# A change to a kernel

A Trainium2 kernel in raw Bass for eight cores. Each change is traced through the code before it is run; then its result is given, and at the end why.

## The inputs

From the reference program:

~~~python
D_MODEL = 1024
BATCH = 8
SEQ = 2048
DEPTH = 2
CHUNK = 64
N_MIXERS = 2
N_ATTN_LAYERS = (DEPTH + 1) // 2
N_LRU_LAYERS = DEPTH // 2
N_HEADS = 16
HEAD_DIM = D_MODEL // N_HEADS
LEFT_CHUNKS = 8
BAND_CHUNKS = LEFT_CHUNKS + 1
MAX_REL_DIST = 128
LRU_WIDTH = D_MODEL
LRU_BLOCKS = 16
LRU_BLOCK_W = LRU_WIDTH // LRU_BLOCKS
LRU_C = 8.0
CONV_WIDTH = 4
D_FF = 2816
NORM_EPS = 1e-6
MASK_VALUE = -1e30
kernel_name = "hybrid_chunked_attn_rglru_macaron"
def setup_inputs(seed: int = 0) -> dict:
    key = jax.random.key(seed)
    ks = jax.random.split(key, 24)
    na, nl = N_ATTN_LAYERS, N_LRU_LAYERS
    u = jax.random.uniform(ks[20], (nl, LRU_WIDTH), jnp.float32, minval=0.9, maxval=0.999)
    s_lam = u ** (1.0 / LRU_C)
    lam = jnp.log(s_lam) - jnp.log1p(-s_lam)
    return {
        "x": _normal(ks[0], (BATCH, SEQ, D_MODEL), 1.0),
        "norm_ffn_pre": 1.0 + _normal(ks[1], (DEPTH, D_MODEL), 0.1),
        "ffn_pre_w_in": _normal(ks[2], (DEPTH, D_MODEL, 2 * D_FF), D_MODEL ** -0.5),
        "ffn_pre_w_out": _normal(ks[3], (DEPTH, D_FF, D_MODEL), D_FF ** -0.5),
        "norm_mix": 1.0 + _normal(ks[4], (DEPTH, D_MODEL), 0.1),
        "norm_ffn_post": 1.0 + _normal(ks[5], (DEPTH, D_MODEL), 0.1),
        "ffn_post_w_in": _normal(ks[6], (DEPTH, D_MODEL, 2 * D_FF), D_MODEL ** -0.5),
        "ffn_post_w_out": _normal(ks[7], (DEPTH, D_FF, D_MODEL), D_FF ** -0.5),
        "attn_w_in": _normal(ks[8], (na, D_MODEL, 3 * D_MODEL), D_MODEL ** -0.5),
        "attn_q_gain": 1.0 + _normal(ks[9], (na, HEAD_DIM), 0.1),
        "attn_k_gain": 1.0 + _normal(ks[10], (na, HEAD_DIM), 0.1),
        "attn_rel_bias": _normal(ks[11], (na, N_HEADS, 2 * MAX_REL_DIST + 1), 0.5),
        "attn_w_out": _normal(ks[12], (na, D_MODEL, D_MODEL), D_MODEL ** -0.5),
        "lru_w_in": _normal(ks[13], (nl, D_MODEL, 2 * LRU_WIDTH), D_MODEL ** -0.5),
        "lru_conv_w": _normal(ks[14], (nl, CONV_WIDTH, LRU_WIDTH), CONV_WIDTH ** -0.5),
        "lru_conv_b": _normal(ks[15], (nl, LRU_WIDTH), 0.02),
        "lru_w_a": _normal(ks[16], (nl, LRU_BLOCKS, LRU_BLOCK_W, LRU_BLOCK_W), LRU_BLOCK_W ** -0.5),
        "lru_b_a": _normal(ks[17], (nl, LRU_WIDTH), 0.1),
        "lru_w_x": _normal(ks[18], (nl, LRU_BLOCKS, LRU_BLOCK_W, LRU_BLOCK_W), LRU_BLOCK_W ** -0.5),
        "lru_b_x": _normal(ks[19], (nl, LRU_WIDTH), 0.1),
        "lru_lambda": lam,
        "lru_w_out": _normal(ks[21], (nl, LRU_WIDTH, D_MODEL), LRU_WIDTH ** -0.5),
    }
~~~

## The kernel

This version passes the check below. Parts that the changes do not touch are left out, as marked.

~~~python
import contextlib
import numpy as np
import concourse.bass as bass
import concourse.mybir as mybir
from concourse.bass_utils import run_bass_kernel_spmd
F32 = mybir.dt.float32
BF16 = mybir.dt.bfloat16
AF = mybir.ActivationFunctionType
ALU = mybir.AluOpType
D = 1024
SEQ = 2048
NB = 8
NCH = 8
NT = 4
TT = 512
DFF = 2816
NF = 22
EPS = 1e-6
NHEAD = 16
GROUPS = [5, 5, 4, 4, 4]
GMAX = 5
ENGS = ("pe", "act", "dve", "pool", "sp")
class T:
    __slots__ = ("name", "last_w", "readers")
    def __init__(self, name=""):
        self.name = name
        self.last_w = None
        self.readers = []
class Op:
    __slots__ = ("eng", "fn", "idx", "deps", "needs_inc", "inc_val", "is_dma", "dma_sem_id", "dma_val")
    def __init__(self, eng, fn, is_dma=False):
        self.eng = eng
        self.fn = fn
        self.idx = -1
        self.deps = []
        self.needs_inc = False
        self.inc_val = 0
        self.is_dma = is_dma
        self.dma_sem_id = None
        self.dma_val = 0
class Prog:
    def __init__(self):
        self.ops = {e: [] for e in ENGS}
        self.pending = {e: [] for e in ENGS}
        self.dma_counts = []
    def new_dma_sem(self):
        self.dma_counts.append(0)
        return len(self.dma_counts) - 1
# ... lines 49 to 58 left out
        self.pending[op.eng] = []
# ... lines 60 to 73 left out
    def op(self, eng, fn, reads=(), writes=(), extra=()):
        self.pending[eng].extend(extra)
        return self._add(Op(eng, fn), list(reads), list(writes))
    def dma(self, eng, fn, sem_id, reads=(), writes=(), extra=()):
        op = Op(eng, fn, is_dma=True)
        op.dma_sem_id = sem_id
        self.dma_counts[sem_id] += 16
        op.dma_val = self.dma_counts[sem_id]
        self.pending[eng].extend(extra)
        return self._add(op, list(reads), list(writes))
    def barrier(self, engs=("pe", "act", "dve")):
        lasts = [self.ops[e][-1] for e in engs if self.ops[e]]
        for e in engs:
            self.pending[e].extend(lasts)
    def emit(self, nc, final_wait_ops=()):
# ... lines 89 to 100 left out
        with contextlib.ExitStack() as st:
            esem = {e: st.enter_context(nc.semaphore("s_" + e)) for e in ENGS}
            dsem = [st.enter_context(nc.semaphore("d_%d" % i)) for i in range(nd)]
            block = st.enter_context(nc.Block())
            def run(e, eng):
                waited_e = {x: 0 for x in ENGS}
                waited_d = [0] * nd
                for op in self.ops[e]:
                    waits = []
                    for d in op.deps:
# ... lines 111 to 114 left out
                        else:
                            if d.eng == e and e == "pe":
                                continue
                            if waited_e[d.eng] < d.inc_val:
                                waits.append((esem[d.eng], d.inc_val))
                                waited_e[d.eng] = d.inc_val
                    best = {}
                    for sem, val in waits:
                        k = id(sem)
                        if k not in best or best[k][1] < val:
                            best[k] = (sem, val)
                    waits = list(best.values())
                    embed = None
                    if waits and not op.is_dma:
                        embed = waits.pop()
                    for sem, val in waits:
                        eng.wait_ge(sem, val)
                    ins = op.fn(eng)
                    if embed is not None:
# ... lines 134 to 144 left out
            def _(eng):
                run("sp", eng)
            @block.tensor
            def _(eng):
                run("pe", eng)
            @block.scalar
            def _(eng):
                run("act", eng)
            @block.vector
            def _(eng):
                run("dve", eng)
            @block.gpsimd
            def _(eng):
                run("pool", eng)
CV_GAIN = 0
CV_QG = 48
CV_KG = 49
CV_CW = 50
CV_CB = 82
CV_BA = 90
CV_BX = 98
CV_LAM = 106
CV_C = 114
NCV = 130
DC_NEGC = 64
NDC = 80
class Builder:
    def __init__(self, n_sub=6):
        self.n_sub = n_sub
        self.nc = bass.Bass("TRN2", target_bir_lowering=False)
        self.P = Prog()
# ... lines 176 to 186 left out
        self.lwout_d = dt("lru_wout", [D, D], F32, kind="ExternalInput").ap()
# ... lines 188 to 190 left out
        self.arena_t = nc.alloc_sbuf_tensor("arena", [128, nbytes // 2], BF16)
        self.arena_bytes = nbytes
        self.off = 0
        self.pall = nc.alloc_psum_tensor("ps", [128, 8 * 512], F32)
        self.psum = [self.pall[:, i * 512:(i + 1) * 512] for i in range(8)]
        self.ps_t = [T("ps%d" % i) for i in range(8)]
        self.xT = self.alloc([128, NCH, SEQ], F32)
        self.x_t = [[T() for _ in range(NT)] for _ in range(NCH)]
        self.hT = self.alloc([128, NCH, SEQ], BF16)
        self.h_t = [[T() for _ in range(NT)] for _ in range(NCH)]
# ... lines 201 to 203 left out
        self.dc_t = T("dc")
# ... lines 205 to 207 left out
        self.rs2 = self.alloc([128, 2 * TT], F32)
        self.rs = [self.rs2[:, 0:TT], self.rs2[:, TT:2 * TT]]
        self.rs_t = [T(), T()]
# ... lines 211 to 215 left out
        self.WAflat = self.alloc([128, 3 * 3072], BF16)
        self.WA = [self.WAflat[:, i * 3072:(i + 1) * 3072] for i in range(3)]
        self.WA_t = [T() for _ in range(3)]
        self.WA_sem = [self.P.new_dma_sem() for _ in range(3)]
        self.NWB = 2 * GMAX
        self.WBflat = self.alloc([128, self.NWB * 1024], BF16)
        self.WBall = self.WBflat.rearrange("p (a b) -> p a b", a=self.NWB)
        self.WB_t = [T() for _ in range(self.NWB)]
        self.WB_sem = [self.P.new_dma_sem() for _ in range(self.NWB)]
        self.bias_sem = self.P.new_dma_sem()
        self.norm_done = set()
        self.arena_base = self.off
        self.sem_c = self.P.new_dma_sem()
        self.sem_x = [self.P.new_dma_sem() for _ in range(NCH)]
        self.sem_o = self.P.new_dma_sem()
        self.sem_misc = self.P.new_dma_sem()
        self.wa_cnt = 0
        self.out_ops = []
    def alloc(self, shape, dtype):
        esz = 4 if dtype == F32 else 2
        n = 1
        for s in shape[1:]:
            n *= s
        nb = n * esz
        off = self.off
        self.off = (off + nb + 63) // 64 * 64
        assert self.off <= self.arena_bytes, ("SBUF overflow", self.off, self.arena_bytes)
        v = self.arena_t[:, off // 2: off // 2 + nb // 2]
        if dtype == F32:
            v = v.bitcast(F32)
        if len(shape) == 3:
            v = v.rearrange("p (a b) -> p a b", a=shape[1])
        elif len(shape) == 4:
            v = v.rearrange("p (a b c) -> p a b c", a=shape[1], b=shape[2])
        return v
    def phase_begin(self):
        self.off = self.arena_base
        if getattr(self, "pre_norm_lasts", None):
            self.phase_lasts = self.pre_norm_lasts
            self.pre_norm_lasts = None
        else:
            self.phase_lasts = [self.P.ops[e][-1] for e in ("pe", "act", "dve") if self.P.ops[e]]
        for e in ("pe", "act", "dve"):
            self.P.pending[e].extend(self.phase_lasts)
    def mm(self, bank, out_ap, lhsT, rhs, start, stop, reads):
        self.P.op("pe", lambda e: e.matmul(out_ap, lhsT, rhs, start=start, stop=stop),
                  reads=reads, writes=[self.ps_t[bank]])
    def act(self, out, in_, func, reads, writes, scale=None, bias=None):
        kw = {}
        if scale is not None:
            kw["scale"] = scale
        if bias is not None:
            kw["bias"] = bias
        self.P.op("act", lambda e: e.activation(out=out, in_=in_, func=func, **kw), reads=reads, writes=writes)
    def stt(self, out, in0, scalar, in1, op0, op1, reads, writes):
        self.P.op("dve", lambda e: e.scalar_tensor_tensor(out=out, in0=in0, scalar=scalar, in1=in1, op0=op0, op1=op1),
                  reads=reads, writes=writes)
    def tt(self, out, in0, in1, op, reads, writes, eng="dve"):
        self.P.op(eng, lambda e: e.tensor_tensor(out=out, in0=in0, in1=in1, op=op), reads=reads, writes=writes)
    def ts(self, out, in0, s1, s2, op0, op1, reads, writes, eng="dve"):
        if op1 is None:
            self.P.op(eng, lambda e: e.tensor_scalar(out=out, in0=in0, scalar1=s1, scalar2=None, op0=op0),
                      reads=reads, writes=writes)
        else:
            self.P.op(eng, lambda e: e.tensor_scalar(out=out, in0=in0, scalar1=s1, scalar2=s2, op0=op0, op1=op1),
                      reads=reads, writes=writes)
    def cvcol(self, c, n=1):
        return self.cv[:, c:c + n]
    def dccol(self, c, n=1):
        return self.dc[:, c:c + n]
    def init(self):
        P = self.P
# ... lines 288 to 302 left out
        wr = [self.dc_t]
# ... lines 304 to 307 left out
        cl = self.dc[:, 8:16]
# ... lines 309 to 312 left out
        self.act(s0, s0, AF.Exp, rd, wr, scale=-1.0)
# ... lines 314 to 322 left out
        self.ts(self.dc[:, 16:24], cl, 0.5, None, ALU.mult, None, rd, wr)
        self.ts(self.dc[:, 24:32], self.cvcol(CV_BA, 8), 0.5, None, ALU.mult, None, rd, wr)
        self.ts(self.dc[:, 32:40], self.cvcol(CV_BX, 8), 0.5, None, ALU.mult, None, rd, wr)
    def rmsnorm_tile(self, n, t):
        if (n, t) in self.norm_done:
            return
        self.norm_done.add((n, t))
        NB_ = 6
        tsl = slice(t * TT, (t + 1) * TT)
        for c in range(NCH):
            k = self.sq_cnt % self.NSQ
            self.sq_cnt += 1
            self.act(self.sq[k], self.xT[:, c, tsl], AF.Square, [self.x_t[c][t]], [self.sq_t[k]])
            self.mm(NB_, self.psum[NB_], self.ones, self.sq[k], c == 0, c == NCH - 1,
                    [self.sq_t[k], self.const_t])
        r = self.rs_cnt % 2
        self.rs_cnt += 1
        self.act(self.rs[r], self.psum[NB_], AF.Ln, [self.ps_t[NB_]], [self.rs_t[r]], scale=1.0 / D, bias=EPS)
        RB = 7
        self.act(self.psum[RB], self.rs[r], AF.Exp, [self.rs_t[r]], [self.ps_t[RB]], scale=-0.5)
        for c in range(NCH):
            self.stt(self.hT[:, c, tsl], self.xT[:, c, tsl], self.cvcol(CV_GAIN + n * 8 + c), self.psum[RB],
                     ALU.mult, ALU.mult, [self.x_t[c][t], self.ps_t[RB], self.cv_t], [self.h_t[c][t]])
    def rmsnorm(self, n):
        for t in range(NT):
            self.rmsnorm_tile(n, t)
    def norm_part(self, n, t, c):
        if c == 0:
            if (n, t) in self.norm_done:
                self._np_skip = True
                return
            self._np_skip = False
            self.norm_done.add((n, t))
        if self._np_skip:
            return
        tsl = slice(t * TT, (t + 1) * TT)
        k = self.sq_cnt % self.NSQ
        self.sq_cnt += 1
        self.act(self.sq[k], self.xT[:, c, tsl], AF.Square, [self.x_t[c][t]], [self.sq_t[k]])
        self.mm(6, self.psum[6], self.ones, self.sq[k], c == 0, c == NCH - 1, [self.sq_t[k], self.const_t])
        if c == NCH - 1:
            r = self.rs_cnt % 2
            self.rs_cnt += 1
            self.act(self.rs[r], self.psum[6], AF.Ln, [self.ps_t[6]], [self.rs_t[r]], scale=1.0 / D, bias=EPS)
            RB = 7
            self.act(self.psum[RB], self.rs[r], AF.Exp, [self.rs_t[r]], [self.ps_t[RB]], scale=-0.5)
            for cc_ in range(NCH):
                self.stt(self.hT[:, cc_, tsl], self.xT[:, cc_, tsl], self.cvcol(CV_GAIN + n * 8 + cc_), self.psum[RB],
                         ALU.mult, ALU.mult, [self.x_t[cc_][t], self.ps_t[RB], self.cv_t], [self.h_t[cc_][t]])
    def tail_norm(self, t):
        nn = self.next_norm
        if nn is None:
            return
        if t == NT - 1:
            self.pre_norm_lasts = [self.P.ops[e][-1] for e in ("pe", "act", "dve") if self.P.ops[e]]
        if t >= 1:
            self.rmsnorm_tile(nn, t - 1)
        if t == NT - 1:
            self.rmsnorm_tile(nn, t)
    def ffn(self, fi, n):
        P = self.P
# ... lines 384 to 394 left out
        def load_win(j):
            s = self.wa_cnt % 3
            self.wa_cnt += 1
            wa_slot[j] = s
            P.dma("pool", lambda e: e.dma_start(out=self.WA[s][:, 0:2048], in_=self.fwin_d[fi, j], max_dma_last_dim=4096),
                  self.WA_sem[s], writes=[self.WA_t[s]])
        def load_wout(gi):
            for jl, j in enumerate(groups[gi]):
                s = (gi % 2) * GMAX + jl
                P.dma("pool", lambda e, s=s, j=j: e.dma_start(out=self.WBall[:, s, :], in_=self.fwout_d[fi, j * 128:(j + 1) * 128, :],
                                                                max_dma_last_dim=4096),
                      self.WB_sem[s], writes=[self.WB_t[s]])
        for j in range(3):
            load_win(j)
        first_phase = (fi == 0)
# ... lines 410 to 413 left out
        cnt = [0, 0]
# ... lines 415 to 455 left out
        for gi, grp in enumerate(groups):
# ... lines 457 to 461 left out
    def attention(self, n):
        P = self.P
# ... lines 464 to 480 left out
        E = [self.WBflat[:, j * 1024:(j + 1) * 1024].rearrange("p (h q) -> p h q", h=2) for j in (8, 9)]
# ... lines 482 to 484 left out
        NE = 3
        NV = 4
# ... lines 487 to 490 left out
        def load_pair(i):
            s = i % 3
            P.dma("pool", lambda e: e.dma_start(out=self.WA[s], in_=self.awin_d[i], max_dma_last_dim=4096),
                  self.WA_sem[s], writes=[self.WA_t[s]])
        def load_bias(i, extra=()):
            P.dma("sp", lambda e: e.dma_start(out=bsrc, in_=self.bias_d[i]), self.bias_sem, writes=[bs_t], extra=extra)
        def conv_bias(i):
            for hh in range(2):
                self.act(expB[i % 2][:, hh, :], bsrc[:, hh, :], AF.Exp, [bs_t, self.dc_t], [eb_t[i % 2]],
                         bias=self.dccol(DC_NEGC + 2 * i + hh))
            P.op("dve", lambda e: e.memset(expB[i % 2][64:128, :, 0:64], 0.0), writes=[eb_t[i % 2]])
            if i + 1 < 8:
                load_bias(i + 1)
        for i in range(3):
            load_pair(i)
        load_bias(0, extra=self.phase_lasts)
# ... lines 507 to 509 left out
        rs2 = self.rs2
        rs2v = rs2.rearrange("p (w q) -> p w q", w=2)
        def P1(p, t, which, bank, half=None):
            s = p % 3
            r = t % 2
# ... lines 515 to 586 left out
        out_w = [None] * 8
        out_wt = [None] * 8
        def load_out_w(i):
            if i < 6:
                dst = self.WBall[:, i, :]
                wt, sem = self.WB_t[i], self.WB_sem[i]
            else:
                dst = self.WA[2][:, (i - 6) * 1024:(i - 5) * 1024]
                wt, sem = self.WA_t[2], self.WA_sem[2]
            P.dma("pool", lambda e: e.dma_start(out=dst, in_=self.awout_d[i * 128:(i + 1) * 128, :], max_dma_last_dim=4096),
                  sem, writes=[wt])
            out_w[i] = dst
            out_wt[i] = wt
        def out_chunk(t, c, bank, half=None):
            tsl = slice(t * TT, (t + 1) * TT)
            for i in (range(8) if half is None else range(4 * half, 4 * half + 4)):
                self.mm(bank, self.psum[bank], out_w[i][:, c * 128:(c + 1) * 128], attnT[:, i, tsl], i == 0, i == 7,
                        [out_wt[i], at_t[i][t]])
            if half == 0:
                return
            self.tt(self.xT[:, c, tsl], self.psum[bank], self.xT[:, c, tsl], ALU.add,
                    [self.ps_t[bank], self.x_t[c][t]], [self.x_t[c][t]])
# ... lines 609 to 659 left out
        LA = 2
# ... lines 661 to 712 left out
                self.norm_part(self.next_norm, 0, c)
        for t in range(1, NT):
            self.tail_norm(t)
    def out_proj(self, w_d, yT, y_t, extra=()):
        P = self.P
        for i in range(8):
            P.dma("pool", lambda e, i=i: e.dma_start(out=self.WBall[:, i, :], in_=w_d[i * 128:(i + 1) * 128, :], max_dma_last_dim=4096),
                  self.WB_sem[i], writes=[self.WB_t[i]], extra=extra)
        cnt = 0
        for t in range(NT):
            tsl = slice(t * TT, (t + 1) * TT)
            for c in range(NCH):
                b = cnt % 2
                cnt += 1
                for i in range(8):
                    self.mm(b, self.psum[b], self.WBall[:, i, c * 128:(c + 1) * 128], yT[:, i, tsl], i == 0, i == 7,
                            [self.WB_t[i], y_t[i][t]])
                self.tt(self.xT[:, c, tsl], self.psum[b], self.xT[:, c, tsl], ALU.add,
                        [self.ps_t[b], self.x_t[c][t]], [self.x_t[c][t]])
                if self.next_norm is not None and t >= 1:
                    self.norm_part(self.next_norm, t - 1, c)
            self.tail_norm(t)
    def lru(self, n):
        P = self.P
        self.phase_begin()
        H = 2 * TT
        yT = self.alloc([128, NCH, SEQ], BF16)
        y_t = [[T() for _ in range(NT)] for _ in range(NCH)]
# ... lines 741 to 743 left out
        halo = [self.alloc([128, 4], F32) for _ in range(2)]
        halo_t = [T(), T()]
        carry = self.alloc([128, 4], F32)
        carry_t = T()
        names = ("xc", "tha", "thx", "Ab", "gw")
        bufs = [{}, {}]
        tts = [{}, {}]
        for j, nm in enumerate(names):
            bufs[0][nm] = self.alloc([128, H], F32)
            bufs[1][nm] = self.WBflat[:, j * 2 * H:(j + 1) * 2 * H].bitcast(F32)
            tts[0][nm] = T()
            tts[1][nm] = T()
        xc3 = [bufs[0]["xc"], bufs[1]["xc"], self.alloc([128, H], F32)]
        xc3_t = [tts[0]["xc"], tts[1]["xc"], T()]
        lbd = self.lbd_d.rearrange("p (c s m) -> p c s m", c=8, s=2)
        xb2 = self.pall[:, 0:2 * TT]
        g2 = self.pall[:, 2 * TT:4 * TT]
        ra2 = self.pall[:, 4 * TT:6 * TT]
        rx2 = self.pall[:, 6 * TT:8 * TT]
        XB, GB, RA, RX = [self.ps_t[0], self.ps_t[1]], [self.ps_t[2], self.ps_t[3]], [self.ps_t[4], self.ps_t[5]], [self.ps_t[6], self.ps_t[7]]
        def load_bd(c, extra=()):
            b = c % 2
            P.dma("sp", lambda e: e.dma_start(out=bd[b], in_=lbd[:, c, :, :]), bd_sem[b], writes=[bd_t[b]], extra=extra)
        def load_w(c):
            s = self.wa_cnt % 3
            self.wa_cnt += 1
            P.dma("pool", lambda e: e.dma_start(out=self.WA[s][:, 0:2048], in_=self.lwin_d[c], max_dma_last_dim=4096),
                  self.WA_sem[s], writes=[self.WA_t[s]])
            return s
        slots = {}
        for c in range(3):
            slots[c] = load_w(c)
        load_bd(0, extra=self.phase_lasts)
        load_bd(1, extra=self.phase_lasts)
        self.rmsnorm(n)
        units = [(c, m) for c in range(NCH) for m in range(2)]
        nu = len(units)
        xbv = [self.pall[:, 0:2 * TT], self.pall[:, 2 * TT:4 * TT]]
        XBT = [[self.ps_t[0], self.ps_t[1]], [self.ps_t[2], self.ps_t[3]]]
        g2 = self.pall[:, 4 * TT:6 * TT]
        GB = [self.ps_t[4], self.ps_t[5]]
        def XB(k):
            c, m = units[k]
            s = slots[c]
            w = self.WA[s][:, 0:2048].rearrange("p (k m) -> p k m", k=8)
            wt = self.WA_t[s]
            pb = 2 * (k % 2)
            for hf in range(2):
                t = 2 * m + hf
                tsl = slice(t * TT, (t + 1) * TT)
                for kc in range(NCH):
                    self.mm(pb + hf, self.psum[pb + hf], w[:, kc, 0:128], self.hT[:, kc, tsl], kc == 0, kc == NCH - 1,
                            [wt, self.h_t[kc][t]])
        def CONV(k):
            c, m = units[k]
            u = k % 2
            pu = (k - 1) % 2
            xb2 = xbv[k % 2]
            XBk = XBT[k % 2]
            cw = [self.cvcol(CV_CW + j * 8 + c) for j in range(4)]
            cb = self.cvcol(CV_CB + c)
            P.op("dve", lambda e: e.tensor_copy(out=halo[u][:, 0:3], in_=xb2[:, H - 3:H]), reads=XBk, writes=[halo_t[u]])
            xc = xc3[k % 3]
            xct = xc3_t[k % 3]
            self.ts(xc, xb2, cw[3], cb, ALU.mult, ALU.add, XBk + [self.cv_t], [xct])
            for j in (2, 1, 0):
                sh = 3 - j
                self.stt(xc[:, sh:H], xb2[:, 0:H - sh], cw[j], xc[:, sh:H], ALU.mult, ALU.add,
                         XBk + [self.cv_t, xct], [xct])
                if m > 0:
                    self.stt(xc[:, 0:sh], halo[pu][:, 3 - sh:3], cw[j], xc[:, 0:sh], ALU.mult, ALU.add,
                             [halo_t[pu], self.cv_t, xct], [xct])
        def G(k):
            c, m = units[k]
            u = k % 2
            B_, Tt = bufs[u], tts[u]
            xc = xc3[k % 3]
            xct = xc3_t[k % 3]
            b = c % 2
            hba = self.dccol(24 + c)
            hbx = self.dccol(32 + c)
            for hf in range(2):
                hs = slice(hf * TT, (hf + 1) * TT)
                self.mm(6, self.psum[6], bd[b][:, 0, :], xc[:, hs], True, True, [bd_t[b], xct])
                self.mm(7, self.psum[7], bd[b][:, 1, :], xc[:, hs], True, True, [bd_t[b], xct])
                self.act(B_["tha"][:, hs], self.psum[6], AF.Tanh, [self.ps_t[6], self.dc_t], [Tt["tha"]], scale=0.5, bias=hba)
                self.act(B_["thx"][:, hs], self.psum[7], AF.Tanh, [self.ps_t[7], self.dc_t], [Tt["thx"]], scale=0.5, bias=hbx)
            if m == 1 and c + 2 < NCH:
                load_bd(c + 2)
        def A2(k):
            c, m = units[k]
            s = slots[c]
            w = self.WA[s][:, 0:2048].rearrange("p (k m) -> p k m", k=8)
            wt = self.WA_t[s]
            for hf in range(2):
                t = 2 * m + hf
                tsl = slice(t * TT, (t + 1) * TT)
                for kc in range(NCH):
                    self.mm(4 + hf, self.psum[4 + hf], w[:, kc, 128:256], self.hT[:, kc, tsl], kc == 0, kc == NCH - 1,
                            [wt, self.h_t[kc][t]])
        def B_rest(k):
            c, m = units[k]
            u = k % 2
            B_, Tt = bufs[u], tts[u]
            cl = self.dccol(8 + c)
            hcl = self.dccol(16 + c)
            tha, Ab, gw = B_["tha"], B_["Ab"], B_["gw"]
            self.act(Ab, tha, AF.Exp, [Tt["tha"], self.dc_t], [Tt["Ab"]], scale=hcl, bias=hcl)
            self.act(tha, tha, AF.Exp, [Tt["tha"], self.dc_t], [Tt["tha"]], scale=cl, bias=cl)
            self.ts(tha, tha, 1.0, None, ALU.min, None, [Tt["tha"]], [Tt["tha"]])
            self.act(gw, g2, AF.Square, GB, [Tt["gw"]], scale=0.21145921)
            self.stt(gw, gw, 1.0, g2, ALU.add, ALU.mult, [Tt["gw"]] + GB, [Tt["gw"]])
            self.act(gw, gw, AF.Tanh, [Tt["gw"]], [Tt["gw"]], scale=0.7978845608)
            self.stt(gw, gw, 1.0, g2, ALU.add, ALU.mult, [Tt["gw"]] + GB, [Tt["gw"]])
            self.act(tha, tha, AF.Sqrt, [Tt["tha"]], [Tt["tha"]], scale=-0.0625, bias=0.0625)
        def C(k):
            c, m = units[k]
            u = k % 2
            B_, Tt = bufs[u], tts[u]
            tha, thx, Ab, gw = B_["tha"], B_["thx"], B_["Ab"], B_["gw"]
            xc = xc3[k % 3]
            xct = xc3_t[k % 3]
            self.ts(thx, thx, 1.0, 1.0, ALU.add, ALU.mult, [Tt["thx"]], [Tt["thx"]], eng="pool")
            self.tt(thx, thx, xc, ALU.mult, [Tt["thx"], xct], [Tt["thx"]], eng="pool")
            self.tt(thx, thx, tha, ALU.mult, [Tt["thx"], Tt["tha"]], [Tt["thx"]], eng="pool")
            if m == 0:
                P.op("dve", lambda e: e.tensor_tensor_scan(out=tha, data0=Ab, data1=thx, initial=0.0,
                                                           op0=ALU.mult, op1=ALU.add),
                     reads=[Tt["Ab"], Tt["thx"]], writes=[Tt["tha"]])
                P.op("dve", lambda e: e.tensor_copy(out=carry[:, 0:1], in_=tha[:, H - 1:H]), reads=[Tt["tha"]], writes=[carry_t])
            else:
                P.op("dve", lambda e: e.tensor_tensor_scan(out=tha, data0=Ab, data1=thx,
                                                           initial=carry[:, 0:1], op0=ALU.mult, op1=ALU.add),
                     reads=[Tt["Ab"], Tt["thx"], carry_t], writes=[Tt["tha"]])
            self.tt(yT[:, c, m * H:(m + 1) * H], gw, tha, ALU.mult, [Tt["gw"], Tt["tha"]],
                    [y_t[c][2 * m], y_t[c][2 * m + 1]], eng="pool")
        XB(0)
        CONV(0)
        G(0)
        A2(0)
        XB(1)
        CONV(1)
        XB(2)
        for k in range(nu):
            B_rest(k)
            if k + 1 < nu:
                G(k + 1)
                A2(k + 1)
            if k + 2 < nu:
                CONV(k + 2)
            if k + 3 < nu:
                XB(k + 3)
            C(k)
            if k + 1 < nu:
                c1, m1 = units[k + 1]
                if m1 == 1 and c1 + 3 < NCH:
                    slots[c1 + 3] = load_w(c1 + 3)
        lasts = [P.ops[e][-1] for e in ("pe", "act", "dve", "pool")]
        self.out_proj(self.lwout_d, yT, y_t, extra=lasts)
    def store_tile(self, c, t):
        tsl = slice(t * TT, (t + 1) * TT)
        op = self.P.dma("sp", lambda e: e.dma_start(out=self.out_d[c * 128:(c + 1) * 128, tsl], in_=self.xT[:, c, tsl]),
                        self.sem_o, reads=[self.x_t[c][t]])
        self.out_ops.append(op)
        self.stored.add((c, t))
    def finish(self):
        P = self.P
        for t in range(NT):
            for c in range(NCH):
                if (c, t) not in self.stored:
                    self.store_tile(c, t)
        for op in self.out_ops:
            op.dma_val = self.out_ops[-1].dma_val
        P.emit(self.nc, final_wait_ops=self.out_ops)
    def build(self):
        self.init()
        subs = [lambda: self.ffn(0, 0), lambda: self.attention(1), lambda: self.ffn(1, 2),
                lambda: self.ffn(2, 3), lambda: self.lru(4), lambda: self.ffn(3, 5)]
        self.stored = set()
        for k in range(self.n_sub):
            self.next_norm = (k + 1) if k + 1 < self.n_sub else None
            self.final_phase = (k == self.n_sub - 1)
            subs[k]()
        self.finish()
        return self.nc
def prep_shared(inp):
# ... lines 930 to 935 left out
    cvec[:, CV_QG] = np.tile(np.asarray(inp["attn_q_gain"][0], f32), 2)
    cvec[:, CV_KG] = np.tile(np.asarray(inp["attn_k_gain"][0], f32), 2)
# ... lines 938 to 944 left out
    def win_tiles(w):
        w = np.asarray(w, f32).reshape(8, 128, 2, NF, 128)
        return np.ascontiguousarray(w.transpose(3, 1, 0, 2, 4)).reshape(NF, 128, 2048)
# ... lines 948 to 974 left out
_NC_CACHE = {}
def get_nc(n_sub=6):
    if n_sub not in _NC_CACHE:
        _NC_CACHE[n_sub] = Builder(n_sub).build()
    return _NC_CACHE[n_sub]
def kernel(**inputs):
    x = np.asarray(inputs["x"], np.float32)
    shared = prep_shared(inputs)
    in_maps = []
    for b in range(NB):
        m = dict(shared)
        m["xT"] = np.ascontiguousarray(x[b].T)
        in_maps.append(m)
    nc = Builder(6).build()
    res = run_bass_kernel_spmd(nc, in_maps, core_ids=list(range(NB)))
    out = np.stack([np.ascontiguousarray(res.results[b]["outT"].T) for b in range(NB)])
    return out.astype(np.float32)
~~~

## The check

Each version is built for the chip and then run in the instruction-level simulator with its race detector on. The run must end, and the outputs must be finite and agree with the reference within bounds. A version can fail by a data race, a semaphore race, a deadlock, NaN or inf, wrong values, a read of memory that it has not written, or a refusal by the build. The simulator fills memory that was never written with NaN and refuses most reads of bytes that still belong to an earlier tile. The race detector takes semaphore waits and drains, with what follows from them, as order. Queue order serves between TensorE's matmuls and transposes, except in the row-tile case below; on another engine it does not order a compute instruction's write after an earlier compute instruction's read, whatever the distance. It also counts as data races, when nothing orders them, two engines on one PSUM bank and 32-partition quadrant, reads included; two matmuls from different row tiles of one tiling mode into one bank and quadrant; and two Pool instructions in which different Q7 cores both read or both write the same 16 partitions, the cores being counted from each operand's start partition. A wait on an engine's compute instruction covers its earlier compute instructions. Most reads of SBUF or PSUM bytes last written under another tensor's name are refused, padding included.

## Change 1, to the kernel above

~~~diff
--- before.py
+++ after.py
@@ -230,6 +230,7 @@
         self.sem_o = self.P.new_dma_sem()
         self.sem_misc = self.P.new_dma_sem()
         self.wa_cnt = 0
+        self.wb_extra = []
         self.out_ops = []
     def alloc(self, shape, dtype):
         esz = 4 if dtype == F32 else 2
@@ -323,11 +324,10 @@
         self.ts(self.dc[:, 16:24], cl, 0.5, None, ALU.mult, None, rd, wr)
         self.ts(self.dc[:, 24:32], self.cvcol(CV_BA, 8), 0.5, None, ALU.mult, None, rd, wr)
         self.ts(self.dc[:, 32:40], self.cvcol(CV_BX, 8), 0.5, None, ALU.mult, None, rd, wr)
-    def rmsnorm_tile(self, n, t):
+    def rmsnorm_tile(self, n, t, NB_=6, RB=7):
         if (n, t) in self.norm_done:
             return
         self.norm_done.add((n, t))
-        NB_ = 6
         tsl = slice(t * TT, (t + 1) * TT)
         for c in range(NCH):
             k = self.sq_cnt % self.NSQ
@@ -338,7 +338,6 @@
         r = self.rs_cnt % 2
         self.rs_cnt += 1
         self.act(self.rs[r], self.psum[NB_], AF.Ln, [self.ps_t[NB_]], [self.rs_t[r]], scale=1.0 / D, bias=EPS)
-        RB = 7
         self.act(self.psum[RB], self.rs[r], AF.Exp, [self.rs_t[r]], [self.ps_t[RB]], scale=-0.5)
         for c in range(NCH):
             self.stt(self.hT[:, c, tsl], self.xT[:, c, tsl], self.cvcol(CV_GAIN + n * 8 + c), self.psum[RB],
@@ -375,9 +374,9 @@
             return
         if t == NT - 1:
             self.pre_norm_lasts = [self.P.ops[e][-1] for e in ("pe", "act", "dve") if self.P.ops[e]]
-        if t >= 1:
+        if t >= 1 and not (nn == 4 and t == NT - 1):
             self.rmsnorm_tile(nn, t - 1)
-        if t == NT - 1:
+        if t == NT - 1 and nn != 4:
             self.rmsnorm_tile(nn, t)
     def ffn(self, fi, n):
         P = self.P
@@ -403,7 +402,7 @@
                 s = (gi % 2) * GMAX + jl
                 P.dma("pool", lambda e, s=s, j=j: e.dma_start(out=self.WBall[:, s, :], in_=self.fwout_d[fi, j * 128:(j + 1) * 128, :],
                                                                 max_dma_last_dim=4096),
-                      self.WB_sem[s], writes=[self.WB_t[s]])
+                      self.WB_sem[s], writes=[self.WB_t[s]], extra=self.wb_extra)
         for j in range(3):
             load_win(j)
         first_phase = (fi == 0)
@@ -713,28 +712,13 @@
                 self.norm_part(self.next_norm, 0, c)
         for t in range(1, NT):
             self.tail_norm(t)
-    def out_proj(self, w_d, yT, y_t, extra=()):
-        P = self.P
-        for i in range(8):
-            P.dma("pool", lambda e, i=i: e.dma_start(out=self.WBall[:, i, :], in_=w_d[i * 128:(i + 1) * 128, :], max_dma_last_dim=4096),
-                  self.WB_sem[i], writes=[self.WB_t[i]], extra=extra)
-        cnt = 0
-        for t in range(NT):
-            tsl = slice(t * TT, (t + 1) * TT)
-            for c in range(NCH):
-                b = cnt % 2
-                cnt += 1
-                for i in range(8):
-                    self.mm(b, self.psum[b], self.WBall[:, i, c * 128:(c + 1) * 128], yT[:, i, tsl], i == 0, i == 7,
-                            [self.WB_t[i], y_t[i][t]])
-                self.tt(self.xT[:, c, tsl], self.psum[b], self.xT[:, c, tsl], ALU.add,
-                        [self.ps_t[b], self.x_t[c][t]], [self.x_t[c][t]])
-                if self.next_norm is not None and t >= 1:
-                    self.norm_part(self.next_norm, t - 1, c)
-            self.tail_norm(t)
     def lru(self, n):
         P = self.P
-        self.phase_begin()
+        self.off = self.arena_base
+        self.pre_norm_lasts = None
+        self.phase_lasts = [P.ops["pe"][-1]]
+        for e in ("act", "dve"):
+            P.pending[e].extend(self.phase_lasts)
         H = 2 * TT
         yT = self.alloc([128, NCH, SEQ], BF16)
         y_t = [[T() for _ in range(NT)] for _ in range(NCH)]
@@ -745,161 +729,260 @@
         halo_t = [T(), T()]
         carry = self.alloc([128, 4], F32)
         carry_t = T()
-        names = ("xc", "tha", "thx", "Ab", "gw")
-        bufs = [{}, {}]
-        tts = [{}, {}]
-        for j, nm in enumerate(names):
-            bufs[0][nm] = self.alloc([128, H], F32)
-            bufs[1][nm] = self.WBflat[:, j * 2 * H:(j + 1) * 2 * H].bitcast(F32)
-            tts[0][nm] = T()
-            tts[1][nm] = T()
-        xc3 = [bufs[0]["xc"], bufs[1]["xc"], self.alloc([128, H], F32)]
-        xc3_t = [tts[0]["xc"], tts[1]["xc"], T()]
+        pool_ = [self.alloc([128, H], F32) for _ in range(8)]
+        pool_ += [self.WBflat[:, j * 2 * H:(j + 1) * 2 * H].bitcast(F32) for j in range(5)]
+        tails = self.WAflat.bitcast(F32).rearrange("p (s m) -> p s m", s=3)[:, 0:2, 1024:1536]
+        RING = {}
+        RING_t = {}
+        k0 = 0
+        for nm, cnt in (("xc", 2), ("thx", 4), ("Ab", 3), ("tha", 4)):
+            RING[nm] = pool_[k0:k0 + cnt]
+            RING_t[nm] = [T() for _ in range(cnt)]
+            k0 += cnt
+        gw = [self.rs2.rearrange("p (a b) -> p a b", a=2), tails]
+        gw_t = [self.rs_t, [T()]]
         lbd = self.lbd_d.rearrange("p (c s m) -> p c s m", c=8, s=2)
-        xb2 = self.pall[:, 0:2 * TT]
-        g2 = self.pall[:, 2 * TT:4 * TT]
-        ra2 = self.pall[:, 4 * TT:6 * TT]
-        rx2 = self.pall[:, 6 * TT:8 * TT]
-        XB, GB, RA, RX = [self.ps_t[0], self.ps_t[1]], [self.ps_t[2], self.ps_t[3]], [self.ps_t[4], self.ps_t[5]], [self.ps_t[6], self.ps_t[7]]
+        def buf(nm, k):
+            i = k % len(RING[nm])
+            return RING[nm][i], RING_t[nm][i]
         def load_bd(c, extra=()):
             b = c % 2
             P.dma("sp", lambda e: e.dma_start(out=bd[b], in_=lbd[:, c, :, :]), bd_sem[b], writes=[bd_t[b]], extra=extra)
+        slots = {}
         def load_w(c):
             s = self.wa_cnt % 3
             self.wa_cnt += 1
             P.dma("pool", lambda e: e.dma_start(out=self.WA[s][:, 0:2048], in_=self.lwin_d[c], max_dma_last_dim=4096),
                   self.WA_sem[s], writes=[self.WA_t[s]])
-            return s
-        slots = {}
+            slots[c] = s
         for c in range(3):
-            slots[c] = load_w(c)
+            load_w(c)
         load_bd(0, extra=self.phase_lasts)
         load_bd(1, extra=self.phase_lasts)
-        self.rmsnorm(n)
         units = [(c, m) for c in range(NCH) for m in range(2)]
         nu = len(units)
-        xbv = [self.pall[:, 0:2 * TT], self.pall[:, 2 * TT:4 * TT]]
-        XBT = [[self.ps_t[0], self.ps_t[1]], [self.ps_t[2], self.ps_t[3]]]
-        g2 = self.pall[:, 4 * TT:6 * TT]
-        GB = [self.ps_t[4], self.ps_t[5]]
-        def XB(k):
+        xb2 = self.pall[:, 0:2 * TT]
+        XBk = [self.ps_t[0], self.ps_t[1]]
+        g2 = [self.pall[:, (2 + 2 * j) * TT:(4 + 2 * j) * TT].rearrange("p (a b) -> p a b", a=2) for j in range(2)]
+        GB = [self.ps_t[2:4], self.ps_t[4:6]]
+        def proj(k, col, pb, halves=(0, 1)):
             c, m = units[k]
             s = slots[c]
             w = self.WA[s][:, 0:2048].rearrange("p (k m) -> p k m", k=8)
             wt = self.WA_t[s]
-            pb = 2 * (k % 2)
-            for hf in range(2):
+            for hf in halves:
                 t = 2 * m + hf
                 tsl = slice(t * TT, (t + 1) * TT)
                 for kc in range(NCH):
-                    self.mm(pb + hf, self.psum[pb + hf], w[:, kc, 0:128], self.hT[:, kc, tsl], kc == 0, kc == NCH - 1,
+                    self.mm(pb + hf, self.psum[pb + hf], w[:, kc, col:col + 128], self.hT[:, kc, tsl], kc == 0, kc == NCH - 1,
                             [wt, self.h_t[kc][t]])
+        def XB(k, halves=(0, 1)):
+            proj(k, 0, 0, halves)
+        def GM(k, halves=(0, 1)):
+            proj(k, 128, 2 + 2 * (k % 2), halves)
+        def GELU(k):
+            i = k % 2
+            self.act(gw[i], g2[i], AF.Gelu_apprx_tanh, GB[i], gw_t[i])
         def CONV(k):
             c, m = units[k]
             u = k % 2
             pu = (k - 1) % 2
-            xb2 = xbv[k % 2]
-            XBk = XBT[k % 2]
             cw = [self.cvcol(CV_CW + j * 8 + c) for j in range(4)]
             cb = self.cvcol(CV_CB + c)
-            P.op("dve", lambda e: e.tensor_copy(out=halo[u][:, 0:3], in_=xb2[:, H - 3:H]), reads=XBk, writes=[halo_t[u]])
-            xc = xc3[k % 3]
-            xct = xc3_t[k % 3]
+            xc, xct = buf("xc", k)
             self.ts(xc, xb2, cw[3], cb, ALU.mult, ALU.add, XBk + [self.cv_t], [xct])
             for j in (2, 1, 0):
                 sh = 3 - j
                 self.stt(xc[:, sh:H], xb2[:, 0:H - sh], cw[j], xc[:, sh:H], ALU.mult, ALU.add,
                          XBk + [self.cv_t, xct], [xct])
-                if m > 0:
+            if m == 0:
+                P.op("dve", lambda e: e.tensor_copy(out=halo[u][:, 0:3], in_=xb2[:, H - 3:H]), reads=XBk, writes=[halo_t[u]])
+            else:
+                for j in (2, 1, 0):
+                    sh = 3 - j
                     self.stt(xc[:, 0:sh], halo[pu][:, 3 - sh:3], cw[j], xc[:, 0:sh], ALU.mult, ALU.add,
                              [halo_t[pu], self.cv_t, xct], [xct])
-        def G(k):
+        def BD(k, halves=(0, 1)):
             c, m = units[k]
-            u = k % 2
-            B_, Tt = bufs[u], tts[u]
-            xc = xc3[k % 3]
-            xct = xc3_t[k % 3]
+            xc, xct = buf("xc", k)
+            tha, that = buf("tha", k)
+            thx, thxt = buf("thx", k)
             b = c % 2
             hba = self.dccol(24 + c)
             hbx = self.dccol(32 + c)
-            for hf in range(2):
+            for hf in halves:
                 hs = slice(hf * TT, (hf + 1) * TT)
                 self.mm(6, self.psum[6], bd[b][:, 0, :], xc[:, hs], True, True, [bd_t[b], xct])
                 self.mm(7, self.psum[7], bd[b][:, 1, :], xc[:, hs], True, True, [bd_t[b], xct])
-                self.act(B_["tha"][:, hs], self.psum[6], AF.Tanh, [self.ps_t[6], self.dc_t], [Tt["tha"]], scale=0.5, bias=hba)
-                self.act(B_["thx"][:, hs], self.psum[7], AF.Tanh, [self.ps_t[7], self.dc_t], [Tt["thx"]], scale=0.5, bias=hbx)
-            if m == 1 and c + 2 < NCH:
+                self.act(tha[:, hs], self.psum[6], AF.Tanh, [self.ps_t[6], self.dc_t], [that], scale=0.5, bias=hba)
+                self.act(thx[:, hs], self.psum[7], AF.Tanh, [self.ps_t[7], self.dc_t], [thxt], scale=0.5, bias=hbx)
+            if m == 1 and 1 in halves and c + 2 < NCH:
                 load_bd(c + 2)
-        def A2(k):
+        def EXP2(k):
             c, m = units[k]
-            s = slots[c]
-            w = self.WA[s][:, 0:2048].rearrange("p (k m) -> p k m", k=8)
-            wt = self.WA_t[s]
-            for hf in range(2):
-                t = 2 * m + hf
-                tsl = slice(t * TT, (t + 1) * TT)
-                for kc in range(NCH):
-                    self.mm(4 + hf, self.psum[4 + hf], w[:, kc, 128:256], self.hT[:, kc, tsl], kc == 0, kc == NCH - 1,
-                            [wt, self.h_t[kc][t]])
-        def B_rest(k):
+            tha, that = buf("tha", k)
+            Ab, Abt = buf("Ab", k)
+            cl = self.dccol(8 + c)
+            self.act(Ab, tha, AF.Exp, [that, self.dc_t], [Abt], scale=cl, bias=cl)
+        def EXP1(k):
             c, m = units[k]
-            u = k % 2
-            B_, Tt = bufs[u], tts[u]
-            cl = self.dccol(8 + c)
+            tha, that = buf("tha", k)
             hcl = self.dccol(16 + c)
-            tha, Ab, gw = B_["tha"], B_["Ab"], B_["gw"]
-            self.act(Ab, tha, AF.Exp, [Tt["tha"], self.dc_t], [Tt["Ab"]], scale=hcl, bias=hcl)
-            self.act(tha, tha, AF.Exp, [Tt["tha"], self.dc_t], [Tt["tha"]], scale=cl, bias=cl)
-            self.ts(tha, tha, 1.0, None, ALU.min, None, [Tt["tha"]], [Tt["tha"]])
-            self.act(gw, g2, AF.Square, GB, [Tt["gw"]], scale=0.21145921)
-            self.stt(gw, gw, 1.0, g2, ALU.add, ALU.mult, [Tt["gw"]] + GB, [Tt["gw"]])
-            self.act(gw, gw, AF.Tanh, [Tt["gw"]], [Tt["gw"]], scale=0.7978845608)
-            self.stt(gw, gw, 1.0, g2, ALU.add, ALU.mult, [Tt["gw"]] + GB, [Tt["gw"]])
-            self.act(tha, tha, AF.Sqrt, [Tt["tha"]], [Tt["tha"]], scale=-0.0625, bias=0.0625)
-        def C(k):
+            self.act(tha, tha, AF.Exp, [that, self.dc_t], [that], scale=hcl, bias=hcl)
+        def MIN(k):
+            Ab, Abt = buf("Ab", k)
+            self.ts(Ab, Ab, 1.0, None, ALU.min, None, [Abt], [Abt])
+        def SQ(k):
+            Ab, Abt = buf("Ab", k)
+            self.act(Ab, Ab, AF.Sqrt, [Abt], [Abt], scale=-0.25, bias=0.25)
+        def MUL1(k):
+            xc, xct = buf("xc", k)
+            thx, thxt = buf("thx", k)
+            self.ts(thx, thx, 1.0, 1.0, ALU.add, ALU.mult, [thxt], [thxt], eng="pool")
+            self.tt(thx, thx, xc, ALU.mult, [thxt, xct], [thxt], eng="pool")
+        def MUL2(k):
+            Ab, Abt = buf("Ab", k)
+            thx, thxt = buf("thx", k)
+            self.tt(thx, thx, Ab, ALU.mult, [thxt, Abt], [thxt], eng="pool")
+        def SCAN(k):
             c, m = units[k]
-            u = k % 2
-            B_, Tt = bufs[u], tts[u]
-            tha, thx, Ab, gw = B_["tha"], B_["thx"], B_["Ab"], B_["gw"]
-            xc = xc3[k % 3]
-            xct = xc3_t[k % 3]
-            self.ts(thx, thx, 1.0, 1.0, ALU.add, ALU.mult, [Tt["thx"]], [Tt["thx"]], eng="pool")
-            self.tt(thx, thx, xc, ALU.mult, [Tt["thx"], xct], [Tt["thx"]], eng="pool")
-            self.tt(thx, thx, tha, ALU.mult, [Tt["thx"], Tt["tha"]], [Tt["thx"]], eng="pool")
+            tha, that = buf("tha", k)
+            thx, thxt = buf("thx", k)
+            hb, hbt = buf("Ab", k)
             if m == 0:
-                P.op("dve", lambda e: e.tensor_tensor_scan(out=tha, data0=Ab, data1=thx, initial=0.0,
+                P.op("dve", lambda e: e.tensor_tensor_scan(out=hb, data0=tha, data1=thx, initial=0.0,
                                                            op0=ALU.mult, op1=ALU.add),
-                     reads=[Tt["Ab"], Tt["thx"]], writes=[Tt["tha"]])
-                P.op("dve", lambda e: e.tensor_copy(out=carry[:, 0:1], in_=tha[:, H - 1:H]), reads=[Tt["tha"]], writes=[carry_t])
+                     reads=[that, thxt], writes=[hbt])
+                P.op("dve", lambda e: e.tensor_copy(out=carry[:, 0:1], in_=hb[:, H - 1:H]), reads=[hbt], writes=[carry_t])
             else:
-                P.op("dve", lambda e: e.tensor_tensor_scan(out=tha, data0=Ab, data1=thx,
+                P.op("dve", lambda e: e.tensor_tensor_scan(out=hb, data0=tha, data1=thx,
                                                            initial=carry[:, 0:1], op0=ALU.mult, op1=ALU.add),
-                     reads=[Tt["Ab"], Tt["thx"], carry_t], writes=[Tt["tha"]])
-            self.tt(yT[:, c, m * H:(m + 1) * H], gw, tha, ALU.mult, [Tt["gw"], Tt["tha"]],
+                     reads=[that, thxt, carry_t], writes=[hbt])
+        def Y(k):
+            c, m = units[k]
+            hb, hbt = buf("Ab", k)
+            i = k % 2
+            self.tt(yT[:, c, m * H:(m + 1) * H].rearrange("p (a b) -> p a b", a=2), gw[i],
+                    hb.rearrange("p (a b) -> p a b", a=2), ALU.mult, gw_t[i] + [hbt],
                     [y_t[c][2 * m], y_t[c][2 * m + 1]], eng="pool")
         XB(0)
+        GM(0)
         CONV(0)
-        G(0)
-        A2(0)
+        self.rmsnorm_tile(n, 3, 4, 5)
+        BD(0)
+        GM(1, (0,))
         XB(1)
-        CONV(1)
-        XB(2)
-        for k in range(nu):
-            B_rest(k)
-            if k + 1 < nu:
-                G(k + 1)
-                A2(k + 1)
-            if k + 2 < nu:
-                CONV(k + 2)
-            if k + 3 < nu:
-                XB(k + 3)
-            C(k)
-            if k + 1 < nu:
-                c1, m1 = units[k + 1]
-                if m1 == 1 and c1 + 3 < NCH:
-                    slots[c1 + 3] = load_w(c1 + 3)
-        lasts = [P.ops[e][-1] for e in ("pe", "act", "dve", "pool")]
-        self.out_proj(self.lwout_d, yT, y_t, extra=lasts)
+        GM(1, (1,))
+        out_w = [None] * 8
+        out_wt = [T() for _ in range(8)]
+        out_rd = [[out_wt[i]] + ([self.WA_t[2]] if i in (1, 2) else [self.WA_t[0]] if i in (3, 4) else []) for i in range(8)]
+        xr, xrt = buf("thx", 12)
+        tr, trt = buf("thx", 13)
+        w2, w0 = self.WA[2][:, 0:2048], self.WA[0][:, 0:2048]
+        homes = [(self.WAflat[:, 8192:9216], None), (w2[:, 0:1024], self.WA_t[2]), (w2[:, 1024:2048], self.WA_t[2]),
+                 (w0[:, 0:1024], self.WA_t[0]), (w0[:, 1024:2048], self.WA_t[0])]
+        homes += [(xr.bitcast(BF16)[:, 0:1024], xrt), (xr.bitcast(BF16)[:, 1024:2048], xrt), (tr.bitcast(BF16)[:, 0:1024], trt)]
+        osem = [P.new_dma_sem() for _ in range(5)]
+        def load_out(rows, sem):
+            grp = []
+            for i in rows:
+                ap, tr_ = homes[i]
+                dst = ap
+                out_w[i] = dst
+                wr = [out_wt[i]]
+                ex = list(self.phase_lasts)
+                if tr_ is not None:
+                    ex += ([tr_.last_w] if tr_.last_w is not None else []) + list(tr_.readers)
+                grp.append(P.dma("pool", lambda e, dst=dst, i=i: e.dma_start(out=dst, in_=self.lwout_d[i * 128:(i + 1) * 128, :], max_dma_last_dim=4096),
+                                 osem[sem], writes=wr, extra=ex))
+            for op in grp:
+                op.dma_val = grp[-1].dma_val
+        def omm(t, c, bank, rng):
+            tsl = slice(t * TT, (t + 1) * TT)
+            for i in rng:
+                self.mm(bank, self.psum[bank], out_w[i][:, c * 128:(c + 1) * 128], yT[:, i, tsl], i == 0, i == 7,
+                        out_rd[i] + [y_t[i][t]])
+        def oadd(t, c, bank):
+            tsl = slice(t * TT, (t + 1) * TT)
+            self.tt(self.xT[:, c, tsl], self.psum[bank], self.xT[:, c, tsl], ALU.add,
+                    [self.ps_t[bank], self.x_t[c][t]], [self.x_t[c][t]])
+        for c in range(NCH + 1):
+            u0, u1 = 2 * c, 2 * c + 1
+            if c > 0:
+                GELU(u0 - 2)
+            if 0 < c < NCH:
+                BD(u0)
+            if c > 1:
+                GM(u0 - 1, (1,))
+            if c > 0:
+                GELU(u0 - 1)
+                if c + 2 < NCH:
+                    load_w(c + 2)
+            if c == NCH:
+                break
+            if c == 0:
+                load_out((0,), 0)
+            CONV(u1)
+            if c > 0:
+                SCAN(u0 - 2)
+            BD(u1)
+            MUL1(u0)
+            if c > 0:
+                Y(u0 - 2)
+                SCAN(u0 - 1)
+            MUL1(u1)
+            if c > 0:
+                Y(u0 - 1)
+            if c == NCH - 1:
+                load_out((3, 4), 2)
+            EXP2(u0)
+            EXP2(u1)
+            MIN(u0)
+            EXP1(u0)
+            EXP1(u1)
+            if c + 1 < NCH:
+                XB(u0 + 2)
+                CONV(u0 + 2)
+            MIN(u1)
+            if c > 0:
+                GM(u0)
+                GM(u1, (0,))
+            if c + 1 < NCH:
+                XB(u1 + 2)
+            SQ(u0)
+            MUL2(u0)
+            SQ(u1)
+            MUL2(u1)
+            if c == NCH - 2:
+                load_out((1, 2), 1)
+            if c == NCH - 1:
+                load_out((5, 6), 3)
+                load_out((7,), 4)
+        k0, k1 = nu - 2, nu - 1
+        obank = [0, 1, 6, 7, 2, 3, 4, 5]
+        for c in range(8):
+            omm(0, c, obank[c], range(0, 7))
+        SCAN(k0)
+        Y(k0)
+        SCAN(k1)
+        Y(k1)
+        for c in range(8):
+            omm(0, c, obank[c], range(7, 8))
+            oadd(0, c, obank[c])
+        self.wa_cnt = 10
+        self.wb_extra = [P.ops[e][-1] for e in ("act", "dve", "pool")]
+        cnt = 0
+        for t in range(NT):
+            for c in range(NCH):
+                if t == 0:
+                    continue
+                bank = cnt % 4
+                cnt += 1
+                omm(t, c, bank, range(8))
+                oadd(t, c, bank)
+                if self.next_norm is not None and t >= 1:
+                    self.norm_part(self.next_norm, t - 1, c)
+            self.tail_norm(t)
     def store_tile(self, c, t):
         tsl = slice(t * TT, (t + 1) * TT)
         op = self.P.dma("sp", lambda e: e.dma_start(out=self.out_d[c * 128:(c + 1) * 128, tsl], in_=self.xT[:, c, tsl]),
~~~

### Trace

1. The diff, in order.
- `wb_extra = []` is added and passed as `extra` to the ffn `load_wout` DMAs.
- `rmsnorm_tile` takes its banks as arguments, default 6 and 7.
- `tail_norm` does nothing more than record lasts for `nn == 4, t == 3`.
- `out_proj` goes; `lru` opens with only `P.ops["pe"][-1]` as its phase wait, for ACT and DVE.
- `lru` buffers become rings: xc 2, thx 4, Ab 3, tha 4. Eight are new and five lie on WBflat; gw lies on rs2 and on the tails of WA[0], WA[1].
- GELU becomes one activation. Gate banks are 2,3 for even k and 4,5 for odd k; conv banks are 0,1; block-diagonal banks are 6,7.
- Output rows load into WA[2], WA[0] and thx slots, under five new semaphores. The projection's t=0 uses all eight banks. `wa_cnt = 10`.

2. Who normalizes hT for norm 4? Old `tail_norm(3)` covered tiles 2 and 3, though `norm_done` skips done ones. The new one covers neither; `tail_norm(1)` and `tail_norm(2)` cover 0 and 1. `lru` calls `self.rmsnorm_tile(n, 3, 4, 5)` only. Tile 2 must come from a `norm_part(next_norm, 2, c)` in ffn at t=3, the pattern of the old `out_proj`. Those ffn lines are left out. If absent, `GM(1,(0,))` would read stale hT and give finite wrong values. The split that places tile 2's matmul ahead of tile 3's fits a tile 2 already done. This stays open.

3. Is the lone PE wait enough for the reused arena? ACT and DVE wait on the last PE op of ffn. ffn arena products are consumed by PE in its output matmuls, so ACT and DVE accesses feeding them precede that op. Later residual adds touch xT and PSUM, which have trackers. ffn's buffers are partly left out, so this is as far as the print goes. Pool's first compute, `MUL1(0)`, follows BD's ACT write of thx. Y writes yT only after GELU, also behind the wait. The first two bd DMAs carry `extra=self.phase_lasts`. No hazard in the printed lines.

4. Opening trips. XB(0) fills banks 0,1 from tiles 0,1; GM(0) fills 2,3; CONV(0) reads 0,1. Norm tile 3 uses 4 and 5 through `ps_t`, then GM(1,(0,)) takes bank 4 and GM(1,(1,)) bank 5 after the stt readers. At c=0 CONV(1), BD(1), MUL1, EXP2, EXP1, XB(2), CONV(2), XB(3) follow. CONV(3) comes at c=1 before XB(4). Gates: c=1 does GELU(0), GELU(1), then GM(2), GM(3,(0,)); c=2 does GELU(2), GM(3,(1,)), GELU(3). Each bank is evacuated before reuse.

5. Ring lifetimes, c=3 (u0=6, u1=7). BD(6) writes thx[2], tha[2]; the previous owner k=2 was scanned at c=2. Live k=4,5 occupy slots 0,1, and k=7 takes 3. Ab: SCAN(4) writes slot 1 and SCAN(5) slot 2; Y(4), Y(5) read them. Then EXP2(6) takes slot 0 and EXP2(7) slot 1, after Y(4). xc: CONV(8) writes slot 0 after BD(6) and MUL1(6). Each of these accesses names its T, so the rings hold among them.

6. Values. EXP2 gives Ab = exp(cl·tanh+cl) = a², clamped at 1 by MIN. EXP1 overwrites tha with a, after EXP2 read it. SQ gives 0.5·sqrt(1−a²). MUL1 gives 2·sigmoid·xc, so MUL2 gives the full input term. Formerly 0.25 came with a doubled GELU; now 0.5 goes with an ordinary one. The SCAN uses data0=a, data1=thx. The halo is saved at m=0 in halo[0] and read at m=1 as halo[pu]=halo[0]. The factors cancel exactly as before.

7. Views. WAflat has 4608 fp32, split 3×1536; columns 1024:1536 are bf16 2048:3072 of WA[0] and WA[1], outside `[:, 0:2048]` loads. Row 0's home 8192:9216 is WA[2]'s tail. rs2 is guarded by `self.rs_t`, both entries. GELU reads PSUM on ACT, legal; Pool touches only SBUF. The Trainium skill's ScalarE page names a gelu_apprx_tanh set.

8. Weight slots. Three ffns of NF=22 give wa_cnt 66, so c maps to slot c%3 (part of ffn is left out). c=5 sits in slot 2, last read by GM(11,(1,)) at c=6; rows 1,2 load at the end of c=6 with `tr_.readers` as waits. c=6 sits in slot 0, last read by GM(13,(1,)) at the start of c=7; rows 3,4 load later in c=7. c=7 stays in slot 1. Rows 5 to 7 go to thx[0], thx[1] after SCAN(12), SCAN(13) at c=7; k=14,15 use slots 2,3. No later writer lands on these homes inside `lru`.

9. Could two DMAs on one `osem` release early? `for op in grp: op.dma_val = grp[-1].dma_val` makes the reader wait for 32, so both have landed. The Trainium skill's DMA page warns that only the full count proves landing. The full count is used.

10. Projection. `omm(0, c, obank[c], range(0, 7))` opens eight groups in eight different banks, so no start clears another's bits (the PSUM page of the Trainium skill puts the zero region within a bank). Row 6 tile 0 comes from Y(12). Row 7 comes from Y(14), recorded before `range(7, 8)`. Bank 1's CONV(15) and banks 2 to 5's GELUs are tracked. Later tiles use banks 0 to 3, and norms use 6 and 7 after their adds.

11. Hand-over to ffn(3). wa_cnt 10 gives slots 1, 2, 0. Matmuls of rows 1,2 read `WA_t[2]` and rows 3,4 `WA_t[0]`, so load_win waits for them; row 0's tail is untouched. WB held Ab[2] and tha. WB_t does not know it, but `wb_extra` holds GELU(15), the last oadd and Y(15), later than every lru access there. Arena reuse waits on `pre_norm_lasts`, and PE there follows the Pool Ys.

12. Space. Growth over the old six buffers is 8192 bytes. Known terms: xT 65536, hT 32768, rs2 4096, WA 18432, WB 20480, yT 32768, eight buffers 32768, halo and carry 192: 207040. cv (576 padded) and dc (320), if sized NCV and NDC fp32, give 207936. ones, sq and bd are left out; at 256 for ones and 2048 for bd the sum is 210240. The limit after the skill's 16 KiB carveout is about 208 KiB, and nbytes itself is in left-out lines. The total cannot be closed, so the `SBUF overflow` assert remains a possibility.

13. Weighing. Two unseen points remain: tile 2's norm in ffn, and the last 2 to 3 KiB of arena. The assert would be met first, then wrong values. No printed line shows either fault, and the hand-placed overlays suggest a deliberately fitted space. The riskiest new access is the ffn weight load over Ab and tha in WBflat, closed by `extra=self.wb_extra`. The forecast is a pass, with a reserve for those two points.

Verdict before the run: it passes the check (chance of passing: 72 in 100).

### Result

The version passed the check. It also gave the right result on a Trainium2 chip.

## Why change 1 passed

A near version failed with a data race:

~~~text
RaceCondition: Single-core race (core 0)
WRITE(arena) without proper synchronization with prior op READ(arena) which is PE instruction #9789, but this WRITE is only synchronized with PE instructions through #9760. The current op is SDMA packets on SWDGE queue 0 (qPoolDynamic) engines 0,1,2,3,4,5,6,7,8,9,10,11,12,13,14,15 (#166 on engine 0).
Prior Instruction I-10125 :  PE Matmult wait:S[s_pool]>=127 out=[dt.float32@ps_set:[[4096, 128], [1, 512]]] in=[dt.bfloat16@arena_set+86720:[[106368, 128], [1, 512]], dt.bfloat16@arena_set+59072:[[106368, 128], [1, 128]]] start_tensor_calc=False stop_tensor_calc=True tile_size=(128, 128) tile_position=(0, 0)  update:S[s_pe]++1
[cut]
~~~

From that version to this one (the hunks that bear on the fault; 8 others are left out):

~~~diff
--- before.py
+++ after.py
@@ -865,18 +867,20 @@
                     [y_t[c][2 * m], y_t[c][2 * m + 1]], eng="pool")
         XB(0)
-        self.rmsnorm_tile(n, 2)
-        self.rmsnorm_tile(n, 3)
+        GM(0)
         CONV(0)
-        GM(0)
+        self.rmsnorm_tile(n, 3, 4, 5)
+        BD(0)
         GM(1, (0,))
         XB(1)
+        GM(1, (1,))
         out_w = [None] * 8
         out_wt = [T() for _ in range(8)]
+        out_rd = [[out_wt[i]] + ([self.WA_t[2]] if i in (1, 2) else [self.WA_t[0]] if i in (3, 4) else []) for i in range(8)]
         xr, xrt = buf("thx", 12)
         tr, trt = buf("thx", 13)
-        ar, art = buf("tha", 13)
-        homes = [(self.WAflat[:, 8192:9216], None), (xr, xrt), (xr, xrt), (tr, trt), (tr, trt), (ar, art), (ar, art),
-                 (self.WA[2][:, 0:1024], self.WA_t[2])]
-        half_of = [0, 0, 1, 0, 1, 0, 1, 0]
+        w2, w0 = self.WA[2][:, 0:2048], self.WA[0][:, 0:2048]
+        homes = [(self.WAflat[:, 8192:9216], None), (w2[:, 0:1024], self.WA_t[2]), (w2[:, 1024:2048], self.WA_t[2]),
+                 (w0[:, 0:1024], self.WA_t[0]), (w0[:, 1024:2048], self.WA_t[0])]
+        homes += [(xr.bitcast(BF16)[:, 0:1024], xrt), (xr.bitcast(BF16)[:, 1024:2048], xrt), (tr.bitcast(BF16)[:, 0:1024], trt)]
         osem = [P.new_dma_sem() for _ in range(5)]
         def load_out(rows, sem):
@@ -901,5 +902,5 @@
             for i in rng:
                 self.mm(bank, self.psum[bank], out_w[i][:, c * 128:(c + 1) * 128], yT[:, i, tsl], i == 0, i == 7,
-                        [out_wt[i], y_t[i][t]])
+                        out_rd[i] + [y_t[i][t]])
         def oadd(t, c, bank):
             tsl = slice(t * TT, (t + 1) * TT)
@@ -963,13 +967,13 @@
         SCAN(k1)
         Y(k1)
-        for c in range(4):
+        for c in range(8):
             omm(0, c, obank[c], range(7, 8))
             oadd(0, c, obank[c])
-        self.wa_cnt = 9
+        self.wa_cnt = 10
         self.wb_extra = [P.ops[e][-1] for e in ("act", "dve", "pool")]
         cnt = 0
         for t in range(NT):
             for c in range(NCH):
-                if t == 0 and c < 4:
+                if t == 0:
                     continue
                 bank = cnt % 4
~~~

The place most easily broken is the hand-over of WA to the next ffn. Rows 1 to 4 of the output weights sit in WA[2] and WA[0], and `load_win` overwrites `self.WA[s][:, 0:2048]`, waiting only on what `WA_t[s]` records. The deciding rule comes from the code: an op's wait comes only from accesses listed on a `T`, from `extra` or from a pending phase wait, and `load_win` passes no `extra`.

The near version kept row 7 in `self.WA[2][:, 0:1024]`, but its `omm` read `[out_wt[i], y_t[i][t]]`, so `WA_t[2]` never learned of those matmuls. The message's READ has `stop_tensor_calc=True` and waits for `s_pool>=127`. Its two offsets, 86720 and 59072, fit yT row 7 at tile 0 and WA[2] at c=0: WA, WB and yT are allocated back to back, and the difference of 27648 is 3072 + 10240 + 7 × 2048 elements. #9789 is then the first `range(7, 8)` matmul, after 4 × 7 = 28 matmuls that follow #9760. With `wa_cnt = 9` the loads take slots 0, 1, 2. The wait through #9760 likely comes from slot 1's last gate matmul, and the racing write is likely the slot 2 load; the message does not name its destination.

This version reads `out_rd[i] + [y_t[i][t]]`, with `WA_t[2]` for rows 1, 2 and `WA_t[0]` for rows 3, 4. The `load_win` calls that take slots 2 and 0 therefore wait for those matmuls; slot 1 holds no output rows. Row 0's tail lies outside the loaded columns.

The trace in hindsight. The forecast was right. Step 11 decided it: "Matmuls of rows 1,2 read `WA_t[2]` and rows 3,4 `WA_t[0]`, so load_win waits for them". That is the ordering the near version lacked. Step 13 ranked the WB load as riskiest, while the near failure was in WA, which step 11 had closed. Steps 2, 3, 8 and 12 rested partly on left-out lines. The pass settles step 2's doubt about tile 2's norm and step 12's about space. The printed pitch of 106368 bf16 elements is 212736 bytes, 2496 above that step's partial sum of 210240.

To carry over. When weights are placed in a buffer that a later phase reloads, check that every matmul reading them is recorded on the tracker that the reload waits on, not only on a new per-row tracker.
